# A change to a kernel

A Trainium2 kernel in raw Bass. Each change is traced through the code before it is run; then its result is given, and at the end why.

## The inputs

From the reference program:

~~~python
D_MODEL = 1024
BATCH = 1
SEQ = 256
DEPTH = 1
DEC_BATCH = 1
DEC_SEQ = 512
PAST_LEN = 128
GRID_W = 64
N_MEM = 256
ATT_HEADS = 8
ATT_KV_HEADS = 2
HEAD_DIM = 64
ATT_WIDTH = ATT_HEADS * HEAD_DIM
KV_WIDTH = ATT_KV_HEADS * HEAD_DIM
Q_BLOCK = 128
ROPE_THETA = 10000.0
ROPE_AXIS_DIM = HEAD_DIM // 2
CONV_WIDTH = D_MODEL - ATT_WIDTH
CONV_KSIZE = 31
MIX_WIDTH = ATT_WIDTH + CONV_WIDTH
IN_WIDTH = ATT_WIDTH + 2 * KV_WIDTH + 2 * CONV_WIDTH
MEM_HEADS = 4
MEM_HEAD_DIM = D_MODEL // MEM_HEADS
N_GROUPS = 4
EXPERTS_PER_GROUP = 8
N_EXPERTS = N_GROUPS * EXPERTS_PER_GROUP
TOP_K = 2
D_EXPERT = 256
LN_EPS = 1e-5
RMS_EPS = 1e-6
DEEPNORM_ALPHA = (2.0 * DEPTH) ** 0.25
DEEPNORM_BETA = (8.0 * DEPTH) ** -0.25
kernel_name = 'hybrid_bidir_encoder_gqa_conformer_hmoe'
~~~

The reference program's inputs, by name, type and shape:

~~~text
x_prompt: float32 [1, 256, 1024]
x_sample: float32 [1, 512, 1024]
mem_prompt: float32 [1, 256, 1024]
mem_sample: float32 [1, 256, 1024]
ln_in_g: float32 [1024]
ln_in_b: float32 [1024]
ln_mem_g: float32 [1024]
ln_mem_b: float32 [1024]
w_in: float32 [1, 1024, 1792]
q_norm_g: float32 [1, 64]
k_norm_g: float32 [1, 64]
conv_w: float32 [1, 31, 512]
conv_b: float32 [1, 512]
conv_ln_g: float32 [1, 512]
conv_ln_b: float32 [1, 512]
w_mix_out: float32 [1, 1024, 1024]
ln1_g: float32 [1, 1024]
ln1_b: float32 [1, 1024]
w_cq: float32 [1, 1024, 1024]
w_ck: float32 [1, 1024, 1024]
w_cv: float32 [1, 1024, 1024]
w_co: float32 [1, 1024, 1024]
ln2_g: float32 [1, 1024]
ln2_b: float32 [1, 1024]
w_router_g: float32 [1, 1024, 4]
b_router_g: float32 [1, 4]
w_router_e: float32 [1, 4, 1024, 8]
b_router_e: float32 [1, 4, 8]
w_e_gate: float32 [1, 32, 1024, 256]
w_e_up: float32 [1, 32, 1024, 256]
w_e_down: float32 [1, 32, 256, 1024]
ln3_g: float32 [1, 1024]
ln3_b: float32 [1, 1024]
~~~

## The kernel

This version passes the check below. Parts that the changes do not touch are left out, as marked.

~~~python
from contextlib import ExitStack
import concourse.bass as bass
from concourse import mybir
F32 = mybir.dt.float32
BF16 = mybir.dt.bfloat16
I32 = mybir.dt.int32
U32 = mybir.dt.uint32
ALU = mybir.AluOpType
ACT = mybir.ActivationFunctionType
AX = mybir.AxisListType
P = 128
D = 1024
KC = D // P
SEQS = ((0, 256), (256, 512))
T = sum(n for _, n in SEQS)
NT = T // P
# ... lines 17 to 69 left out
SELF, CROSS = self_units(), cross_units()
# ... lines 71 to 86 left out
def expert_blocks():
# ... lines 88 to 90 left out
    for what in MIX:
# ... lines 92 to 95 left out
        for _ in range(2 if what == "P" else 1):
# ... lines 97 to 107 left out
def load_order():
# ... lines 109 to 112 left out
    return [(what, n) for _, _, n, what in sorted(late)]
def plan_banks():
    place, used, turn = {}, [0] * 8, {}
    def take(kind, key):
        banks = {"mm": (0, 1, 2, 3), "tr": (4, 5), "pv": (6, 7), "first": (4, 5, 6, 7)}[kind]
        b = banks[turn.get(kind, 0) % len(banks)]
        turn[kind] = turn.get(kind, 0) + 1
        place[key] = (b, used[b])
        used[b] += 1
    for i in range(NT):
        for j in range(2):
            take("first", ("hT", 0, i, j))
# ... lines 125 to 163 left out
    for i in range(MT):
        for j in range(2):
            take("tr", ("hT", 1, i, j))
# ... lines 167 to 169 left out
    for i in range(MT, NT):
        for j in range(2):
            take("tr", ("hT", 1, i, j))
# ... lines 173 to 187 left out
    for i in range(NT):
        for j in range(2):
            take("tr", ("hT", 2, i, j))
# ... lines 191 to 196 left out
    for key in ("base", "list"):
        place[key] = (7, used[7])
        used[7] += 1
    return place, used
def encoder(nc, x, mem, w_slabs, lnp, ln_cols, rope_cos, rope_sin, q_gain, k_gain, cpar_dram, w_router, b_router,
            w_gate, w_up, w_down, y):
    place, bank_uses = plan_banks()
    slab_names = [n for n, _ in w_slabs]
# ... lines 205 to 207 left out
    with ExitStack() as ctx:
        def sb(name, shape, dt=F32):
            return ctx.enter_context(nc.sbuf_tensor(name, shape, dt))
        def sem(name):
            return ctx.enter_context(nc.semaphore(name))
        ps = ctx.enter_context(nc.psum_tensor("ps", [P, 8, 512], F32))
        hres = sb("hres", [P, NT, D])
        hT = sb("hT", [P, KC * T])
# ... lines 216 to 221 left out
        hTv = hT[:, :].rearrange("p (k t) -> p k t", k=KC)
# ... lines 223 to 285 left out
        PTP = [hT[:, 2048 * n:2048 * (n + 1)].rearrange("p (h k t) -> p h k t", h=2, k=4) for n in range(2)]
        sprob = [hT[:, 4096 + 512 * n:4096 + 512 * (n + 1)] for n in range(4)]
# ... lines 288 to 294 left out
        xg = [hT[:, D * n:D * (n + 1)] for n in range(2)]
        xT = [hT[:, D * (2 + n):D * (3 + n)].rearrange("p (k t) -> p k t", k=KC) for n in range(2)]
        yo = [hT[:, D * (4 + n):D * (5 + n)] for n in range(2)]
# ... lines 298 to 301 left out
        hot = [[hT[:, 4096 + 384 * n:4096 + 384 * (n + 1)].bitcast(BF16).rearrange("p (t r) -> p t r", t=NT)
                for n in (2 * m, 2 * m + 1)] for m in range(2)]
        ident = sb("ident", [P, P])
        ones = sb("ones", [P, P])
        ones_c = sb("ones_c", [P, P])
        before = sb("before", [P, P])
# ... lines 308 to 359 left out
        held = [rv(NT * 3 * NE // 2).bitcast(BF16).rearrange("p (t a e) -> p t a e", t=NT, a=3) for _ in range(2)]
        rankf = [rv(NT), rv(NT)]
# ... lines 362 to 364 left out
        gsum, pgrp, ev, den = (rv(NT, of="late") for _ in range(4))
# ... lines 366 to 369 left out
        slotf, belowf = rv(NT, of="late"), rv(NT, of="late")
        cnt, keyc, rnk, capc, excess, blocksc, base = (rv(1, of="late") for _ in range(7))
# ... lines 372 to 377 left out
        desc, eiota = rv(EPG, of="fixed"), rv(NE, of="fixed")
        thr, bcol = rv(BLOCKS, of="fixed"), rv(BLOCKS, of="fixed")
        krow, kcol, caprank = rv(NE, of="fixed"), rv(1, of="fixed"), rv(NE, of="fixed")
        ecol = rv(1, of="fixed")
        riotaD = rv(P, of="fixed")
        riota = [riotaD, rv(P, of="fixed2"), rv(P, of="fixed2")]
        jb = rv(BLOCKS, LIST, of="fixed2")
        bank_full = [sem(f"bank_full{b}") for b in range(8)]
        bank_free = [sem(f"bank_free{b}") for b in range(8)]
        first_in = sem("first_in")
        slab_in = [sem(f"slab_in{n}") for n in range(3)]
        x_in = [sem(f"x_in{n}") for n in range(NT)]
        mem_in = [sem(f"mem_in{n}") for n in range(2)]
        gb_in, gb1_in, xgb_in, conv_in, small_in, rope_in = sem("gb_in"), sem("gb1_in"), sem("xgb_in"), sem("conv_in"), sem("small_in"), sem("rope_in")
        const_pool, const_ready = sem("const_pool"), sem("const_ready")
        ln_stats, ln_coef, ln_hat, ln_gain, ln_done = (sem(n) for n in
                                                       ("ln_stats", "ln_coef", "ln_hat", "ln_gain", "ln_done"))
        lncol_in, resid_done = sem("lncol_in"), sem("resid_done")
        dve_step, pool_step = sem("dve_step"), sem("pool_step")
        conv_done = sem("conv_done")
        rqk_ready = sem("rqk_ready")
        u_first, u_ready = sem("u_first"), sem("u_ready")
        mx_combined = sem("mx_combined")
        combined, cv_combined, co_combined = sem("combined"), sem("cv_combined"), sem("co_combined")
        qkv_raw, rot_ready = sem("qkv_raw"), sem("rot_ready")
        tabs_ready = sem("tabs_ready")
        conv_sq, conv_norm, conv_out = sem("conv_sq"), sem("conv_norm"), sem("conv_out")
        part_added, chan_sum, sq_halved, sq_sum = sem("part_added"), sem("chan_sum"), sem("sq_halved"), sem("sq_sum")
        max_ready, inv_ready, prob_ready = sem("max_ready"), sem("inv_ready"), sem("prob_ready")
        h2_stored, route_exp, route_const, route_dve = sem("h2_stored"), sem("route_exp"), sem("route_const"), sem("route_dve")
        table_init, slots_ready, table_done, tab_in = sem("table_init"), sem("slots_ready"), sem("table_done"), sem("tab_in")
        counts_in, ctl_ready = sem("counts_in"), sem("ctl_ready")
        wgu_in = [sem(f"wgu_in{n}") for n in range(GU_SLOTS)]
        wd_in = [sem(f"wd_in{n}") for n in range(D_SLOTS)]
        rows_in = [sem(f"rows_in{n}") for n in range(2)]
        rows_out = [sem(f"rows_out{n}") for n in range(2)]
        gidx_ready, sidx_ready, index_seen = sem("gidx_ready"), sem("sidx_ready"), sem("index_seen")
        rowsT_full, rowsT_a, rowsT_d = sem("rowsT_full"), sem("rowsT_a"), sem("rowsT_d")
        gu_full, silu_done, hid_ready, down_full, yo_a, yo_d = (
            sem(n) for n in ("gu_full", "silu_done", "hid_ready", "down_full", "yo_a", "yo_d"))
# ... lines 418 to 424 stand in the diff
        block = ctx.enter_context(nc.Block())
        def full(eng, key):
            b, n = place[key]
            eng.wait_ge(bank_full[b], n + 1)
            return ps[:, b, :]
        def was_read(eng, key):
            b, n = place[key]
            eng.wait_ge(bank_free[b], n + 1)
        def later(n):
            return not isinstance(n, int) or n >= 1
        def free(key):
            return bank_free[place[key][0]]
        slab_last = {"a": ("a", CC - 1, 1), "g": ("g", CC - 1, 1), "q": ("q", NT - 1), "kv": ("kv", NT - 1)}
        for j in range(2):
            slab_last |= {f"mix{j}": (("mx", 0, "P5"), ("mx", 1, "P3"))[j], f"ck{j}": ("ck", 4 * j + 3), f"cv{j}": ("cv", "P4", MT // 2 - 1),
                          f"cq{j}": ("cq", "P3", CQ_CHUNKS - 1), f"co{j}": ("co", NT - 1, j)}
        slab_last["cv1"] = ("cq", "P5", CQ_CHUNKS - 1)
        def slab_wait(eng, name):
            n = slab_names.index(name)
            eng.wait_ge(slab_in[n % 3], 16 * sum(3 if slab_names[m] in ("mix0", "mix1") else 1
                                                 for m in range(n % 3, n + 1, 3)))
            return n % 3
        LN_X = list(range(NT))
        LN_M = [LN_X[-1] + 1 + i for i in range(MT)]
        LN_1 = [LN_M[-1] + 1 + i for i in range(NT)]
        LN_2 = [LN_1[-1] + 1 + i for i in range(NT)]
        LN_3 = [LN_2[-1] + 1 + i for i in range(NT)]
        SHORT = (LN_2[-1], LN_3[-1])
        FOLD = LN_X + LN_M
        def hats(n):
            return n + 1 - len([m for m in SHORT if m <= n])
        def gains(n):
            return hats(n) - len(FOLD)
        def dones(n):
            return n + 1 - len(FOLD)
        @block.sync
        def _(sp):
            def bcast(v):
                return v.rearrange("(a d) -> a d", a=1).to_broadcast([P, v.shape[0]])
            def load_gb(n):
# ... lines 465 to 548 left out
            sp.wait_ge(scratch_done, 1)
# ... lines 550 to 602 left out
        def pool_gain(pool, n):
            if n in SHORT or n in FOLD:
                return
            rows, g, _ = ln_rows(n)
# ... lines 607 to 609 left out
        def act_hat(act, n):
            if n in SHORT:
                return
            rows, _, _ = ln_rows(n)
# ... lines 614 to 616 left out
        def dve_stats(dve, n, link):
            rows, _, _ = ln_rows(n)
# ... lines 619 to 639 left out
        def _(pool):
# ... lines 641 to 647 left out
            g.memset(ones[:, :], 1.0).then_inc(const_pool, 1)
# ... lines 649 to 654 left out
            g.affine_select(out=before[:, :], in_=ones[:, :], compare_op=ALU.is_gt, fill=0.0, base=0,
                            pattern=[[1, P]], channel_multiplier=-1).then_inc(const_pool, 1)
            pool.wait_ge(const_pool, 6)
            g.tensor_copy(ones_h[:, :], ones[:, :]).then_inc(route_const, 1)
# ... lines 659 to 667 left out
            def residual_rows(tiles):
                pool.wait_ge(xgb_in, 32)
                for i in tiles:
                    full(pool, ("hT", 0, i, 0))
                    full(pool, ("hT", 0, i, 1))
# ... lines 673 to 692 left out
            pool.sem_inc(tabs_ready, 1)
# ... lines 694 to 750 left out
            def row_index(j, k, dst, signal):
                kind, x, y = EXPERT_BLOCKS[j]
                if kind == "pair":
                    e, f = expert(x), expert(y)
                    g.tensor_tensor(dst[:, :], tabs[:, 0, bass.ds(NE * k + e, 1)], tabs[:, 1, bass.ds(NE * k + f, 1)],
                                    ALU.add).then_inc(signal, 1)
                else:
                    e = expert(x)
                    g.tensor_copy(dst[:, :], tabs[:, 2 + y, bass.ds(NE * k + e, 1)]).then_inc(signal, 1)
                pool.wait_ge(signal, j + 1)
                pool.sem_inc(index_seen, 1)
            def expert(n):
                if n < FIXED:
                    return n
                c = 1 + 2 * LIST + RANK_AT[n - FIXED]
                return pool.value_load(ctl[0:1, c:c + 1], min_val=0, max_val=NE - 1)
            def rows_to(b):
                g.indirect_dma_start(xg[b], None, h2_dram, bass.IndirectOffsetOnAxis(ap=gidx[b][:, :], axis=0),
                                     bounds_check=last_token, oob_is_err=False).then_inc(rows_in[b], 16)
            def rows_from(b):
                g.indirect_dma_start(pair_dram, bass.IndirectOffsetOnAxis(ap=sidx[b][:, :], axis=0), yo[b], None,
                                     bounds_check=last_pair, oob_is_err=False).then_inc(rows_out[b], 16)
            def gather(j):
                if j >= 2:
                    pool.wait_ge(rowsT_full, j - 1)
                row_index(j, 0, gidx[j % 2], gidx_ready)
                rows_to(j % 2)
            def scatter(j):
                if j >= 2:
                    pool.wait_ge(rows_out[j % 2], 16 * (j // 2))
                row_index(j, 1, sidx[j % 2], sidx_ready)
                pool.wait_ge(yo_a, j + 1)
                pool.wait_ge(yo_d, j + 1)
                rows_from(j % 2)
            def col(c):
                return tab[:, bass.ds(2 * c, 1)], tab[:, bass.ds(2 * c + 1, 1)]
            pool.wait_ge(route_dve, 5)
            for k in range(2):
                g.tensor_scalar(held[k][:, :, 0, :], pick[k].rearrange("p t g e -> p t (g e)"), ecol, None,
                                ALU.mult).then_inc(low_ready, 1)
            pool.wait_ge(h2_stored, 16 * NT)
            pool.wait_ge(tabs_done, 1)
# ... lines 793 to 798 stand in the diff
                if m + 2 < NSB:
                    gather(m + 2)
                if m >= 1:
                    scatter(m - 1)
            scatter(NSB - 1)
            pool.wait_ge(ctl_ready, 1)
            for b in range(2):
                pool.wait_ge(rows_out[b], 16 * (NSB // 2))
            n_over = pool.value_load(ctl[0:1, 0:1], min_val=0, max_val=LIST)
            with pool.If(n_over > 0):
                pool.wait_ge(table_init, 16)
                for k in range(2):
                    pool.wait_ge(slots_ready, k + 1)
                    for i in range(NT):
                        g.indirect_dma_start(table_dram, bass.IndirectOffsetOnAxis(ap=slots[:, k, i:i + 1], axis=0),
                                             tvals[:, i, k, :], None, bounds_check=T * NE - 1,
                                             oob_is_err=False).then_inc(table_done, 16)
                pool.wait_ge(table_done, 16 * 2 * NT)
                g.dma_start(tab[:, 0:BLOCKS * NE * 2].rearrange("p (b c) -> p b c", b=BLOCKS),
                            table_dram.rearrange("(b p e) t -> p b (e t)", p=P, b=BLOCKS)).then_inc(tab_in, 16)
                pool.wait_ge(tab_in, 16)
                with pool.Fori(0, LIST // 2) as i:
                    with pool.If(2 * i < n_over):
                        cs = [pool.value_load(ctl[0:1, bass.ds(1 + LIST + 2 * i + b, 1)], min_val=0,
                                              max_val=BLOCKS * NE) for b in range(2)]
                        for b in range(2):
                            pool.wait_ge(rowsT_full, NSB + 2 * i)
                            g.tensor_copy(gidx[b][:, :], col(cs[b])[0]).then_inc(gidx_ready, 1)
                            pool.wait_ge(gidx_ready, NSB + 2 * i + b + 1)
                            pool.sem_inc(index_seen, 1)
                            rows_to(b)
                        for b in range(2):
                            g.tensor_copy(sidx[b][:, :], col(cs[b])[1]).then_inc(sidx_ready, 1)
                            pool.wait_ge(sidx_ready, NSB + 2 * i + b + 1)
                            pool.wait_ge(yo_a, NSB + 2 * i + b + 1)
                            pool.wait_ge(yo_d, NSB + 2 * i + b + 1)
                            pool.sem_inc(index_seen, 1)
                            rows_from(b)
                        for b in range(2):
                            pool.wait_ge(rows_out[b], 16 * (NSB // 2 + 1 + i))
            pool.sem_inc(prow_used, 1)
            norms(LN_3)
        @block.scalar
        def _(act):
# ... lines 843 to 849 left out
            def rows_T(layer, i):
                for j in range(2):
                    key = ("hT", layer, i, j)
# ... lines 853 to 855 left out
            def first_T(i):
                key = ("hT", 0, i, 0)
# ... lines 858 to 927 left out
            def exps(kind, units, u0):
                done = []
                def head_out(n):
                    s, h = next((s, h) for m, s, h, _, _ in units if m == n)
# ... lines 932 to 937 left out
                for u, (n, s, h, i, width) in enumerate(units):
# ... lines 939 to 946 left out
                    a.activation(prob[u % 4][:, 0:width], ps[:, place[key][0], 0:width], ACT.Exp,
# ... lines 948 to 952 left out
            def group_out(g):
                n, s, h, i, _ = SELF[4 * g]
# ... lines 955 to 957 left out
            def self_exps(k):
                act.wait_ge(max_ready, k + 1)
                for u in (2 * k, 2 * k + 1):
# ... lines 961 to 964 left out
                    a.activation(sprob[u % 4][:, 0:width], ps[:, place[key][0], 0:width], ACT.Exp,
# ... lines 966 to 1047 left out
            for i in range(NT):
                was_read(act, ("hT", 2, i, 1))
# ... lines 1050 to 1054 left out
            def block_act_T(j, b):
                act.wait_ge(rowsT_full, j + 1)
                a.activation(xT[b][:, 0:4, :], ps[:, 4, :].rearrange("p (k t) -> p k t", k=4),
                             ACT.Copy).then_inc(rowsT_a, 1)
            def block_act(j, b):
# ... lines 1060 to 1062 left out
                a.activation(act_g[b], ps[:, b, 0:FE], ACT.Silu).then_inc(silu_done, 1)
            def block_act_out(j, b, uses):
# ... lines 1065 to 1067 left out
                a.activation(yo[b][:, 0:512], ps[:, 2, :], ACT.Copy).then_inc(yo_a, 1)
# ... lines 1069 to 1087 left out
        def _(dve):
# ... lines 1089 to 1097 left out
            def first_T(i):
                key = ("hT", 0, i, 1)
# ... lines 1100 to 1224 left out
            def pair_max(k):
# ... lines 1226 to 1230 left out
                b, c = place[("sS", 2 * k)][0], 2 * (k % 2)
                v.tensor_reduce(nmax[:, c:c + 2], ps[:, b:b + 2, 0:width], AX.X, ALU.max,
# ... lines 1233 to 1250 left out
            for k in range(STEPS + 3):
# ... lines 1252 to 1272 left out
                if k == MEAN_AT + 1:
                    for s, (_, length) in enumerate(SEQS):
# ... lines 1275 to 1419 left out
            for j in range(2):
                was_read(dve, ("hT", 1, NT - 1, j))
# ... lines 1422 to 1539 left out
                link(v.tensor_tensor(mask, vals, over(top, n), ALU.is_equal))
                link(v.tensor_tensor(mask, mask, along(desc[:, EPG - n:EPG], n), ALU.mult))
                link(v.tensor_reduce(tmp, mask, AX.X, ALU.max))
                link(v.tensor_tensor(out, mask, over(tmp, n), ALU.is_equal))
            gl, el = lg[:, :, 0:GROUPS], lg[:, :, GROUPS:NR]
            first_max(gl, GROUPS, gmx, geq, gm2, G)
            v.tensor_tensor(gex, gl, over(gmx, GROUPS), ALU.subtract).then_inc(route_dve, 1)
            gw = G.rearrange("p t (g a) -> p t g a", a=1).to_broadcast([P, NT, GROUPS, EPG])
            link(v.tensor_tensor(esel4, el.rearrange("p t (g e) -> p t g e", g=GROUPS), gw, ALU.mult))
            link(v.tensor_reduce(esel, esel4.rearrange("p t g e -> p t e g"), AX.X, ALU.add))
            first_max(esel, EPG, v1, eq, m1, H1)
            link(v.scalar_tensor_tensor(out=e2, in0=H1, scalar=-3.0e38, in1=esel, op0=ALU.mult, op1=ALU.add))
            first_max(e2, EPG, v2, eq, m2, H2)
            v.tensor_tensor(ev, v2, v1, ALU.subtract).then_inc(route_dve, 1)
            v.tensor_tensor(e2, H1, H2, ALU.add).then_inc(route_dve, 1)
            dve.wait_ge(route_dve, 3)
            def at_expert(out, H):
                return v.tensor_tensor(out, H.rearrange("p t (a e) -> p t a e", a=1).to_broadcast([P, NT, GROUPS, EPG]),
                                       gw, ALU.mult)
            at_expert(both.rearrange("p t (g e) -> p t g e", g=GROUPS), e2).then_inc(route_dve, 1)
            at_expert(pick[0], H1)
            at_expert(pick[1], H2).then_inc(route_dve, 1)
            dve.wait_ge(route_dve, 5)
            pk = [q.rearrange("p t g e -> p t (g e)") for q in pick]
            for k in range(2):
                v.tensor_tensor(held[k][:, :, 1:3, :], pk[k].rearrange("p t (a e) -> p t a e", a=1).to_broadcast([P, NT, 2, NE]),
                                tilef[k].rearrange("p t (a e) -> p t a e", e=1).to_broadcast([P, NT, 2, NE]), ALU.mult)
            bank = full(dve, "rank")
            v.tensor_copy(ranks, bank[:, 0:NT * NE].rearrange("p (t e) -> p t e", t=NT)).then_inc(free("rank"), 1)
            was_read(dve, "rank")
            def spread(m):
                for k in range(2):
                    if m > 1:
                        full(dve, "firstD")
                    v.tensor_tensor(hot[m % 2][k], along(riota[m], P), over(rankf[k], P), ALU.is_equal).then_inc(hot_ready, 1)
            def tabled(m):
                first = full(dve, ("firstD", "firstA", "firstB")[m])
                def table(n, p0, p1):
                    return v.scalar_tensor_tensor(
                        out=tabs[p0:p1, n, :].rearrange("p (a e) -> p a e", a=2),
# ... lines 1580 to 1585 stand in the diff
                    table(1, 64, P).then_inc(tabs_done, 1)
                    return
                table(1 + m, 0, P).then_inc(tabs_done, 1)
            for k in range(2):
                link(v.tensor_tensor(rkp, ranks, pk[k], ALU.mult))
                link(v.tensor_reduce(rankf[k], rkp, AX.X, ALU.add))
            spread(0)
            bank = full(dve, "count")
            link(v.tensor_copy(cnt[0:NE], bank[0:NE, 0:1]))
            link(v.scalar_tensor_tensor(out=keyc[0:NE], in0=cnt[0:NE], scalar=float(NE), in1=kcol[0:NE],
                                        op0=ALU.mult, op1=ALU.add))
            bank = full(dve, "counts")
            link(v.scalar_tensor_tensor(out=keyr[0:NE], in0=bank[0:NE, 0:NE], scalar=float(NE), in1=krow[0:NE],
                                        op0=ALU.mult, op1=ALU.add))
            tabled(0)
            link(v.tensor_scalar(beats[0:NE], keyr[0:NE], keyc[0:NE], None, ALU.is_gt))
            link(v.tensor_reduce(rnk[0:NE], beats[0:NE], AX.X, ALU.add))
            v.tensor_scalar(at_rank[0:NE], eiota[0:NE], rnk[0:NE], None, ALU.is_equal).then_inc(ranked, 1)
            dve.wait_ge(ranked, 1)
# ... lines 1605 to 1619 stand in the diff
                link(v.scalar_tensor_tensor(out=ranks, in0=ranks, scalar=float(NE), in1=along(eiota, NE),
                                            op0=ALU.mult, op1=ALU.add))
                for k in range(2):
                    link(v.tensor_tensor(rkp, ranks, pk[k], ALU.mult))
                    link(v.tensor_reduce(slotf, rkp, AX.X, ALU.add))
                    link(v.tensor_scalar(belowf, slotf, 0.0, 1.0e5, ALU.is_lt, ALU.mult))
                    link(v.tensor_tensor(slotf, slotf, belowf, ALU.add))
                    v.tensor_copy(slots[:, k, :], slotf).then_inc(slots_ready, 1)
                    dve.wait_ge(slots_ready, k + 1)
                link(v.tensor_tensor(excess[0:NE], cnt[0:NE], capc[0:NE], ALU.subtract))
                link(v.tensor_scalar(more[0:NE], thr[0:NE], excess[0:NE], None, ALU.is_lt))
                v.tensor_reduce(blocksc[0:NE], more[0:NE], AX.X, ALU.add).then_inc(counts_in, 1)
            def late_weights():
                dve.wait_ge(route_exp, 2)
                link(v.tensor_reduce(gsum, gex, AX.X, ALU.add))
                link(v.reciprocal(pgrp, gsum))
                link(v.tensor_scalar(den, ev, 1.0, None, ALU.add))
                link(v.reciprocal(den, den))
                link(v.tensor_tensor(pw[:, 0, :], pgrp, den, ALU.mult))
                link(v.tensor_tensor(pw[:, 1, :], pw[:, 0, :], ev, ALU.mult))
                bank = full(dve, "base")
                link(v.tensor_copy(base[0:NE], bank[0:NE, 0:1]))
                link(v.tensor_scalar(hitm[0:NE], jb[0:NE], base[0:NE], None, ALU.is_equal))
                v.tensor_tensor(hitm[0:NE], hitm[0:NE],
                                more[0:NE].rearrange("p (b a) -> p b a", a=1).to_broadcast([NE, BLOCKS, LIST]),
                                ALU.mult).then_inc(counts_in, 1)
            def late_list():
                bank = full(dve, "list")
                w = BLOCKS * LIST
                link(v.tensor_copy(lst[0:1], bank[0:1, 0:2 * w]))
                le = lst[0:1, 0:w].rearrange("p (b j) -> p j b", j=LIST)
                l1 = lst[0:1, w:2 * w].rearrange("p (b j) -> p b j", j=LIST)
                link(v.tensor_tensor(lstb[0:1].rearrange("p (b j) -> p b j", j=LIST), l1,
                                     bcol[0:1].rearrange("p (b a) -> p b a", a=1).to_broadcast([1, BLOCKS, LIST]),
                                     ALU.mult))
                link(v.tensor_reduce(res[0:1, 0:1], lst[0:1, w:2 * w], AX.X, ALU.add))
                link(v.tensor_reduce(res[0:1, 1:1 + LIST], le, AX.X, ALU.add))
                link(v.tensor_reduce(res[0:1, 1 + LIST:1 + 2 * LIST], lstb[0:1].rearrange("p (b j) -> p j b", j=LIST),
                                     AX.X, ALU.add))
                link(v.scalar_tensor_tensor(out=res[0:1, 1 + LIST:1 + 2 * LIST], in0=res[0:1, 1 + LIST:1 + 2 * LIST],
                                            scalar=float(BLOCKS * NE), in1=res[0:1, 1:1 + LIST],
                                            op0=ALU.add, op1=ALU.add))
                v.tensor_copy(ctl[:, 0:1 + 2 * LIST], res[0:1, :]).then_inc(ctl_ready, 1)
            def block_dve_T(j, b):
                dve.wait_ge(rowsT_full, j + 1)
                v.tensor_copy(xT[b][:, 4:8, :], ps[:, 5, :].rearrange("p (k t) -> p k t", k=4)).then_inc(rowsT_d, 1)
            def block_dve_hT(j, b):
                dve.wait_ge(hidT_full, j + 1)
                v.tensor_copy(hidT[b], ps[:, 6, 0:2 * P].rearrange("p (k t) -> p k t", k=2)).then_inc(hidT_done, 1)
            def block_dve(j, b):
                dve.wait_ge(silu_done, j + 1)
                v.tensor_tensor(hid[b], act_g[b], ps[:, b, FE:2 * FE], ALU.mult).then_inc(hid_ready, 1)
            def block_dve_out(j, b, uses):
                dve.wait_ge(down_full, j + 1)
                if later(uses):
                    dve.wait_ge(rows_out[b], 16 * uses)
                v.tensor_copy(yo[b][:, 512:1024], ps[:, 3, :]).then_inc(yo_d, 1)
            block_dve_T(0, 0)
            for m in range(NSB):
# ... lines 1679 to 1684 stand in the diff
                    block_dve_out(m - 1, (m - 1) % 2, (m - 1) // 2)
                if m == 0:
                    late_slots()
                elif m == 1:
                    late_weights()
                elif m == 2:
                    late_list()
            block_dve_hT(NSB - 1, (NSB - 1) % 2)
            block_dve_out(NSB - 1, (NSB - 1) % 2, (NSB - 1) // 2)
            dve.wait_ge(ctl_ready, 1)
            n_over = dve.value_load(ctl[0:1, 0:1], min_val=0, max_val=LIST)
            with dve.Fori(0, LIST // 2) as i:
                with dve.If(2 * i < n_over):
                    for b in range(2):
                        block_dve_T(NSB + 2 * i + b, b)
                        block_dve(NSB + 2 * i + b, b)
                        block_dve_hT(NSB + 2 * i + b, b)
                        block_dve_out(NSB + 2 * i + b, b, NSB // 2 + i)
            def add_choice(k, c):
                dve.wait_ge(prow_in[2 * k + c], 16)
                if c == 1:
                    dve.wait_ge(summed, 2 * k + 1)
                v.scalar_tensor_tensor(out=hres[:, k, :], in0=prow[2 * k + c], scalar=pw[:, c, k:k + 1],
                                       in1=hres[:, k, :], op0=ALU.mult, op1=ALU.add).then_inc(summed, 1)
            dve.wait_ge(scaled, NT)
            add_choice(0, 0)
            for k, n in enumerate(LN_3):
                add_choice(k, 1)
                if k + 1 < NT:
                    add_choice(k + 1, 0)
                dve.wait_ge(summed, 2 * k + 2)
                dve_stats(dve, n, link)
                if k >= 2:
                    dve_bias(dve, LN_3[k - 2], link)
            for n in LN_3[-2:]:
                dve_bias(dve, n, link)
        @block.tensor
        def _(pe):
            t = nc.tensor
            def claim(key):
                b, n = place[key]
                if n:
                    pe.wait_ge(bank_free[b], n)
                return ps[:, b, :]
            def done(key, last):
                last.then_inc(bank_full[place[key][0]], 1)
# ... lines 1731 to 1738 left out
            def rows_T(layer, i, rows, n):
# ... lines 1740 to 1743 left out
                for j in range(2):
                    key = ("mT", i, j) if layer == "m" else ("hT", layer, i, j)
# ... lines 1746 to 1756 left out
            def warm(times):
                for _ in range(times):
                    t.matmul(ps[:, 0, 0:P], ones[:, :], ones[:, :], start=True, stop=True)
# ... lines 1760 to 1765 left out
            for j in range(2):
                was_read(pe, ("hT", 0, 1, j))
# ... lines 1768 to 1772 left out
            for j in range(2):
                was_read(pe, ("hT", 0, NT - 1, j))
# ... lines 1775 to 1801 left out
            def attention(kind, units, u0):
# ... lines 1803 to 1820 left out
                def values(n):
# ... lines 1822 to 1825 left out
                    _, s, h, _, width = units[us[0]]
# ... lines 1827 to 1829 left out
                    for j in range(2):
                        key = (kind + "O", n, j)
                        claim(key)
                        b = place[key][0]
                        for k in range(width // P):
                            out = ps[:, b, 0:length]
# ... lines 1836 to 1881 left out
            def memory_keys(n):
                c, half = divmod(n, 2)
                bank = claim(("ck", c)) if half == 0 else ps[:, place[("ck", c)][0], :]
# ... lines 1885 to 1890 left out
            def early_mix(n):
# ... lines 1892 to 1898 left out
                bank = claim(key) if half == 0 else ps[:, place[key][0], :]
# ... lines 1900 to 1950 left out
            for a in range(2):
                (A11, A12), _ = mx_rows(a)
# ... lines 1953 to 1995 left out
            for j in range(2):
                was_read(pe, ("hT", 1, MT - 2, j))
# ... lines 1998 to 2025 left out
            def route(i):
                for j in range(2):
                    was_read(pe, ("hT", 2, i, j))
                for k in range(KC):
                    last = t.matmul(logits[:, i * NR:(i + 1) * NR], catv[:, k, i * P:(i + 1) * P], wr[:, k, :],
                                    start=(k == 0), stop=(k == KC - 1))
                return last
            pe.wait_ge(small_in, 32)
            logits = claim("route")
            def co_term(a, term, rows, w):
                bank, wk = claim(("co7", a, term)), w.rearrange("p (k c) -> p k c", k=4)
                for k in range(4):
                    last = t.matmul(bank, rows[:, k, :], wk[:, k, :], start=(k == 0), stop=(k == 3))
                done(("co7", a, term), last)
            def h2_T(i):
                rows_T(2, i, hres[:, i, :], LN_2[i])
            for a in range(CO_PAIRS):
                (A11, A12), (A21, A22) = co_rows(a)
                co_term(a, "P1", A11, coB[0][0])
                co_term(a, "P2", A12, coB[1][0])
                pe.wait_ge(co_combined, 6 + 6 * a)
                co_term(a, "P6", coS["S2"], coT["T2"])
                pe.wait_ge(co_combined, 7 + 6 * a)
                co_term(a, "P7", coS["S3"], coT["T3"])
                if a == 0:
                    pe.wait_ge(co_combined, 9)
                else:
                    h2_T(0)
                co_term(a, "P4", A22, coT["T4"])
                if a == 0:
                    pe.wait_ge(co_combined, 10)
                co_term(a, "P5", coS["S1"], coT["T1"])
                pe.wait_ge(co_combined, 8 + 6 * a)
                co_term(a, "P3", coS["S4"], coB[1][1])
            h2_T(1)
            for i in range(2 * CO_PAIRS, NT):
                for j in range(2):
                    last = product(("co", i, j), lambda k: k, lambda k: hTv[:, k, i * P:(i + 1) * P],
                                   lambda k: wo[j][:, k, :])
                    done(("co", i, j), last)
                    if j == 0:
                        route(i - 4)
                h2_T(i - 2)
            route(2)
            h2_T(NT - 2)
            route(3)
# ... lines 2072 to 2077 stand in the diff
            for i in range(NT - 1):
                m = NT - 1 - i
                last = t.matmul(bank[:, (i + 1) * NE:NT * NE].rearrange("p (t e) -> p t e", t=m), ones_h[:, :],
                                both[:, i:i + 1, :].to_broadcast([P, m, NE]), start=False, stop=(m == 1))
            done("rank", last)
            def first(m):
                key = ("firstD", "firstA", "firstB")[m]
                bank = claim(key)
                if m == 0:
                    pe.wait_ge(low_ready, 2)
                for k in range(2):
                    pe.wait_ge(hot_ready, 2 * m + k + 1)
                    for i in range(NT):
                        last = t.matmul(bank[:, 0:3 * NE], hot[m % 2][k][:, i, :],
                                        held[k][:, i, :, :].rearrange("p a e -> p (a e)"),
                                        start=(k == 0 and i == 0), stop=(k == 1 and i == NT - 1))
                done(key, last)
            bank = claim("count")
            for i in range(NT):
                last = t.matmul(bank[0:NE, 0:1], both[:, i, :], ones_h[:, 0:1], start=(i == 0), stop=(i == NT - 1))
            done("count", last)
            bank = claim("counts")
# ... lines 2100 to 2106 stand in the diff
            done("order", last)
            pe.wait_ge(ranked, 2)
# ... lines 2109 to 2116 stand in the diff
                done("base", last)
            def late_list():
                pe.wait_ge(counts_in, 2)
                w = BLOCKS * LIST
                hits = hitm[0:NE].rearrange("p b j -> p (b j)")
                t.matmul(ps[0:1, 7, 0:w], ecol[0:NE], hits, start=True, stop=True)
                last = t.matmul(ps[0:1, 7, w:2 * w], ones[0:NE, 0:1], hits, start=True, stop=True)
                done("list", last)
            def block_T(j, b, uses):
                pe.wait_ge(rows_in[b], 16 * (uses + 1))
                if not isinstance(j, int) or j >= 1:
                    pe.wait_ge(rowsT_a, j)
                    pe.wait_ge(rowsT_d, j)
                for c in range(KC):
                    last = t.transpose(ps[:, 4 + c // 4, c % 4 * P:(c % 4 + 1) * P], xg[b][:, c:D:KC],
                                       ident[:, :])
                last.then_inc(rowsT_full, 1)
            def gu_out(h0, h1, b):
                return ps[h0:h1, b, :].rearrange("p (m f) -> p m f", m=2)
            def gu_of(slot, k):
                return wgu[slot].rearrange("p (m k f) -> p m k f", m=2, k=KC)[:, :, k, :]
            def block_gu(j):
                b = j % 2
                pe.wait_ge(rowsT_a, j + 1)
                pe.wait_ge(rowsT_d, j + 1)
                for n in experts_of(j):
                    pe.wait_ge(wgu_in[n % GU_SLOTS], 32 * (n // GU_SLOTS + 1))
                if j >= 2:
                    pe.wait_ge(hid_ready, j - 1)
                for k in range(KC):
                    if EXPERT_BLOCKS[j][0] == "pair":
                        for h, n in enumerate(experts_of(j)):
                            last = t.matmul(gu_out(64 * h, 64 * h + 64, b), xT[b][:, k, 64 * h:64 * h + 64],
                                            gu_of(n % GU_SLOTS, k), start=(k == 0), stop=(k == KC - 1))
                    else:
                        last = t.matmul(gu_out(0, P, b), xT[b][:, k, :], gu_of(EXPERT_BLOCKS[j][1] % GU_SLOTS, k),
                                        start=(k == 0), stop=(k == KC - 1))
                last.then_inc(gu_full, 1)
            def block_hT(j, b):
                pe.wait_ge(hid_ready, j + 1)
                if not isinstance(j, int) or j >= 1:
                    pe.wait_ge(hidT_done, j)
                for k in range(2):
                    last = t.transpose(ps[:, 6, k * P:(k + 1) * P], hid[b][:, k:FE:2], ident[:, :])
                last.then_inc(hidT_full, 1)
            def block_down(j):
                b = j % 2
                pe.wait_ge(hidT_done, j + 1)
                for n in experts_of(j):
                    pe.wait_ge(wd_in[n % D_SLOTS], 16 * (n // D_SLOTS + 1))
                if j >= 1:
                    pe.wait_ge(yo_a, j)
                    pe.wait_ge(yo_d, j)
                pair = EXPERT_BLOCKS[j][0] == "pair"
                for n in range(2):
                    for k in range(2):
                        for h, x in enumerate(experts_of(j)):
                            w = wd[x % D_SLOTS].rearrange("p (k f) -> p k f", k=2)
                            h0, h1 = (64 * h, 64 * h + 64) if pair else (0, P)
                            last = t.matmul(ps[h0:h1, 2 + n, :], hidT[b][:, k, h0:h1], w[:, k, n * 512:(n + 1) * 512],
                                            start=(k == 0), stop=(k == 1))
                last.then_inc(down_full, 1)
# ... lines 2179 to 2184 stand in the diff
                    block_T(m + 1, (m + 1) % 2, (m + 1) // 2)
                if m >= 1:
                    block_down(m - 1)
                if m == 1:
                    late_base()
                elif m == 2:
                    late_list()
            block_hT(NSB - 1, (NSB - 1) % 2)
            block_down(NSB - 1)
            pe.wait_ge(ctl_ready, 1)
            n_over = pe.value_load(ctl[0:1, 0:1], min_val=0, max_val=LIST)
            with pe.Fori(0, LIST // 2) as i:
                with pe.If(2 * i < n_over):
                    for b in range(2):
                        j = NSB + 2 * i + b
                        block_T(j, b, NSB // 2 + i)
                        pe.wait_ge(rowsT_a, j + 1)
                        pe.wait_ge(rowsT_d, j + 1)
                        pe.wait_ge(wgu_in[b], 32 * (len(range(b, NE, GU_SLOTS)) + i + 1))
                        for k in range(KC):
                            last = t.matmul(gu_out(0, P, b), xT[b][:, k, :], gu_of(b, k), start=(k == 0),
                                            stop=(k == KC - 1))
                        last.then_inc(gu_full, 1)
                        block_hT(j, b)
                        pe.wait_ge(hidT_done, j + 1)
                        pe.wait_ge(wd_in[b], 16 * (len(range(b, NE, D_SLOTS)) + i + 1))
                        pe.wait_ge(yo_a, j)
                        pe.wait_ge(yo_d, j)
                        w = wd[b].rearrange("p (k f) -> p k f", k=2)
                        for n in range(2):
                            for k in range(2):
                                last = t.matmul(ps[:, 2 + n, :], hidT[b][:, k, :], w[:, k, n * 512:(n + 1) * 512],
                                                start=(k == 0), stop=(k == 1))
                        last.then_inc(down_full, 1)
def rope_tables():
    import numpy as np
    n = max(length for _, length in SEQS)
    t = np.arange(n)
    freq = (np.float32(10000.0) ** (-np.arange(0, 32, 2, dtype=np.float32) / np.float32(32))).astype(np.float32)
    ang = np.concatenate([(t // 64).astype(np.float32)[:, None] * freq,
# ... lines 2225 to 2259 left out
~~~

## The check

Each version is built for the chip and then run in the instruction-level simulator with its race detector on. The run must end, and the outputs must be finite and agree with the reference within bounds. A version can fail by a data race, a semaphore race, a deadlock, NaN or inf, wrong values, a read of memory that it has not written, or a refusal by the build. The simulator fills memory that was never written with NaN and refuses most reads of bytes that still belong to an earlier tile.

## Change 1, to the kernel above

~~~diff
--- before.py
+++ after.py
@@ -418,7 +418,7 @@
         hidT_full, hidT_done = sem("hidT_full"), sem("hidT_done")
         order_ready, ranked, scratch_done = sem("order_ready"), sem("ranked"), sem("scratch_done")
         low_ready = sem("low_ready")
-        hot_ready, tabs_done = sem("hot_ready"), sem("tabs_done")
+        hot_ready, tabs_done, two_gathered = sem("hot_ready"), sem("tabs_done"), sem("two_gathered")
         prow_in = [sem(f"prow_in{n}") for n in range(2 * NT)]
         summed = sem("summed")
         prow_used, y_out, scaled = sem("prow_used"), sem("y_out"), sem("scaled")
@@ -793,6 +793,7 @@
             full(pool, ("co", NT - 1, 1))
             gather(0)
             gather(1)
+            pool.sem_inc(two_gathered, 1)
             pool.wait_ge(tabs_done, 3)
             pool.wait_ge(order_ready, 1)
             for m in range(NSB):
@@ -1580,6 +1581,8 @@
                         in0=first[p0:p1, NE:3 * NE].rearrange("p (a e) -> p a e", a=2), scalar=float(ABSENT),
                         in1=low[p0:p1].rearrange("p (a e) -> p a e", a=1).to_broadcast([p1 - p0, 2, NE]),
                         op0=ALU.add, op1=ALU.add)
+                if m:
+                    dve.wait_ge(tabs_done, m + 1)
                 link(v.tensor_copy(low, first[:, 0:NE]))
                 if m == 0:
                     table(0, 0, 64)
@@ -1605,15 +1608,13 @@
             link(v.tensor_tensor(atcap[0:NE], at_rank[0:NE], caprank[0:NE], ALU.mult))
             link(v.tensor_reduce(capc[0:NE], atcap[0:NE], AX.X, ALU.add))
             v.tensor_scalar(capB[0:NE], ones[0:NE], capc[0:NE], None, ALU.mult).then_inc(ranked, 1)
-            spread(1)
             bank = full(dve, "order")
             v.tensor_copy(ctl[:, 1 + 2 * LIST:1 + 2 * LIST + NE], bank[0:1, 0:NE]).then_inc(order_ready, 1)
             bank = full(dve, "caps")
             v.tensor_copy(capr, bank[:, 0:NE])
-            tabled(1)
+            dve.wait_ge(two_gathered, 1)
+            spread(1)
             spread(2)
-            tabled(2)
-            v.tensor_copy(belowf, rankf[0]).then_inc(scratch_done, 1)
             def late_slots():
                 dve.wait_ge(scratch_done, 1)
                 link(v.tensor_tensor(ranks, ranks, along(capr, NE), ALU.subtract))
@@ -1679,6 +1680,10 @@
                 if m >= 1:
                     block_dve_hT(m - 1, (m - 1) % 2)
                 block_dve(m, m % 2)
+                if m == 0:
+                    tabled(1)
+                    tabled(2)
+                    v.tensor_copy(belowf, rankf[0]).then_inc(scratch_done, 1)
                 if m + 1 < NSB:
                     block_dve_T(m + 1, (m + 1) % 2)
                 if m >= 1:
@@ -2072,6 +2077,11 @@
             route(4)
             h2_T(NT - 1)
             done("route", route(NT - 1))
+            def filler(times):
+                b = place[("hT", 2, NT - 1, 1)][0]
+                for _ in range(times):
+                    t.matmul(ps[:, b, 0:P], ones[:, :], ones[:, :], start=True, stop=True)
+            filler(26)
             pe.wait_ge(route_dve, 4)
             bank = claim("rank")
             t.matmul(bank[:, 0:NT * NE], before_h[:, :], both.rearrange("p t e -> p (t e)"), start=True, stop=False)
@@ -2100,7 +2110,9 @@
             for i in range(NT):
                 last = t.matmul(bank[0:NE, 0:NE], ones_h[:, 0:NE], both[:, i, :], start=(i == 0), stop=(i == NT - 1))
             done("counts", last)
+            filler(12)
             first(0)
+            filler(5)
             pe.wait_ge(ranked, 1)
             bank = claim("order")
             last = t.matmul(bank[0:1, 0:NE], ecol[0:NE], at_rank[0:NE], start=True, stop=True)
@@ -2109,8 +2121,7 @@
             bank = claim("caps")
             last = t.matmul(bank[:, 0:NE], capB[0:NE], ident[0:NE, 0:NE], start=True, stop=True)
             done("caps", last)
-            first(1)
-            first(2)
+            filler(12)
             def late_base():
                 pe.wait_ge(counts_in, 1)
                 last = t.matmul(ps[0:NE, 7, 0:1], before[0:NE, 0:NE], blocksc[0:NE], start=True, stop=True)
@@ -2179,6 +2190,9 @@
             block_T(0, 0, 0)
             for m in range(NSB):
                 block_gu(m)
+                if m == 0:
+                    first(1)
+                    first(2)
                 if m >= 1:
                     block_hT(m - 1, (m - 1) % 2)
                 if m + 1 < NSB:
~~~

### Trace

1. The diff, in order.
 - Semaphores: adds `two_gathered`.
 - Pool: after `gather(0)` and `gather(1)`, `pool.sem_inc(two_gathered, 1)` precedes the wait `tabs_done >= 3`.
 - DVE `tabled`: `if m: dve.wait_ge(tabs_done, m + 1)` is placed before the write of `low`.
 - DVE before the block loop: `spread(1)` moves behind the reads of "order" and "caps" and behind `two_gathered >= 1`. `tabled(1)`, `tabled(2)` and the `scratch_done` increment are removed there.
 - DVE block loop, m = 0: `tabled(1)`, `tabled(2)` and the `scratch_done` increment reappear after `block_dve(0, 0)`.
 - PE: `filler` matmuls (26, 12, 5, 12) write columns 0:128 of the bank of `("hT", 2, NT - 1, 1)`.
 - PE: `first(1)` and `first(2)` move from after "caps" to after `block_gu(0)`.

2. Can `two_gathered` be reached? Pool needs `tabs_done >= 1`, `h2_stored`, and the "co" bank signal. `tabled(0)` on DVE runs before the new wait and ends in `table(1, 64, P).then_inc(tabs_done, 1)`. For j = 0 and 1, `gather` skips its `rowsT_full` wait (`if j >= 2`); `row_index` waits only on its own `gidx_ready`, 1 then 2. So Pool reaches the increment, and DVE passes `two_gathered >= 1`. The increment follows the issue of the gathers, not their landing, but `spread` does not read `xg`.

3. What does `spread` write at its new place? `hot[m % 2][k]` starts at hT column 4096 + 384·n: n = 0, 1 for m = 0 and 2, for m = 1, n = 2, 3, so columns 4096 to 5632. `xg` is 0 to 2048 and `xT` 2048 to 4096, so block 0's gather and transposes do not overlap it. `yo[0]` is 4096 to 5120 and `yo[1]` 5120 to 6144, so `yo` does. DVE and ACT write `yo[0]` only after `down_full >= 1`. That comes from `block_down(0)` at m = 1, behind `first(1)` and `first(2)` on PE. The Trainium skill's TensorE page says MATMULs start and complete in program order, so the reads of `hot` are finished. `spread(2)` reuses `hot[0]`; `full(dve, "firstD")` covers `first(0)`'s reads.

4. Are the counts of `hot_ready` kept? `spread(0)` gives 1 and 2, `spread(1)` 3 and 4, `spread(2)` 5 and 6. `first(m)` waits 2m + k + 1: 3, 4 for m = 1 and 5, 6 for m = 2. All six increments precede the DVE block loop, so PE is not held there by DVE.

5. The new wait in `tabled` needs its values run by hand. The increments of `tabs_done` printed are `table(1, 64, P).then_inc(tabs_done, 1)`, followed by `return`, for m = 0, and `table(1 + m, 0, P).then_inc(tabs_done, 1)` for m = 1 and 2. `table(0, 0, 64)` carries none. The total is 3, which matches Pool's `pool.wait_ge(tabs_done, 3)`.
 - m = 0: `if m:` is false, no wait. Value afterwards 1.
 - m = 1: DVE waits `tabs_done >= 2`. The value is 1.
 - m = 2: DVE would wait `tabs_done >= 3`, when the earlier calls have given 2.
 In each later call the threshold is the value that the same call produces at its own end.

6. Can the wait at m = 1 be met by something else? The only increment that makes 2 is `table(1 + m, 0, P).then_inc(tabs_done, 1)`, which stands after the wait on DVE's own queue. The skill's PSUM page calls the VectorE queue strict FIFO, so a later instruction cannot run ahead of the blocked one. Could the guard have been meant to see another engine's increment? Pool only waits on `tabs_done`; the PE, ACT and DVE code printed contains no other increment of it. The left-out SP and ACT lines cannot be read, but a fourth increment would disagree with Pool's use of 3 as all three tables ready. DVE therefore stops for ever in `tabled(1)`.

7. Does execution reach it? DVE must pass `block_dve(0, 0)`, waiting on `silu_done >= 1`, hence on `gu_full` from `block_gu(0)`. That needs `rows_in[0]`, `rowsT_a`, `rowsT_d` and the first weights. `block_dve_T(0, 0)` is before the loop, so `rowsT_d` reaches 1. `tabled(1)` then also passes `full(dve, "firstA")` if PE gets through `first(1)`. Should block 0 itself stall earlier, the ending is still a stall.

8. Who is stuck with DVE? Pool sits at `tabs_done >= 3`, so neither scatter nor gather(2) goes out. PE goes on to `block_T(1)` and then waits in `block_gu(1)` for `rowsT_d >= 2`, which `block_dve_T(1, 1)` after `tabled(2)` would give. SP waits at `sp.wait_ge(scratch_done, 1)`, whose increment follows `tabled(2)`. No outside event frees any of them.

9. A second stall path: does SP's `scratch_done` wait come before weights that block 0 needs? The increment now depends on `block_dve(0)`, so it would close a cycle. The loads on either side of line 549 are left out, so this stays undecided.

10. PSUM for the moved `first(1)` and `first(2)`: banks 4 and 5 are rewritten by `block_T(1)`, and bank 0 holds block 0's gate and up sums until `block_dve(0)`. The banks of "firstA" and "firstB" are assigned in left-out lines, so a clash cannot be shown. In banks 1, 2, 3, 6 or 7 the next block writer stands behind `block_gu(1)`'s wait on `rowsT_d >= 2`, after both tables.

11. `filler`: `ones` is fp32 [128, 128] in SBUF, and 128 columns fit one 2 KiB bank. `route(NT - 1)` has waited `was_read` for its hT bank, and `block_T(0)` later overwrites it from the same engine in order. Whether "counts", "firstD" or "caps" share that bank is decided in left-out lines.

12. Weighing: the self-wait in step 5 is certain on every schedule that reaches it, and needs no unseen bank. Steps 9 to 11 remain open and weaker. The forecast is a hang: DVE at `tabs_done >= 2` with the value at 1, Pool, PE and SP behind it.

Verdict before the run: it deadlocks (chance of passing: 3 in 100).

### Result

The version deadlocked.

~~~text
DeadlockException: Deadlock detected!
simulate(): machine quiescent with 10 timeline(s) still parked — deadlock:
  Core 0: DVE waits for an instruction of its own.
  The program has branches, so an instruction said to be still to come may never run.
  Core 0: DVE is stuck at I-5243 (TensorCopy, kernel.py:1586): tabs_done (Sem209) is 1 and must be >= 2. DVE I-5245 (TensorScalarPtr, kernel.py:1579) would add 1, but comes 1 instruction after this wait, on the same engine; 1 more instruction would add to it.
  Core 0: ACT is stuck at I-3527 (Activation, kernel.py:1064): gu_full (Sem196) is 1 and must be >= 2. PE I-7792 (Matmult, kernel.py:2160) would add 1, but comes 16 instructions after I-7776, where PE is stuck; 22 more instructions would add to it.
  Core 0: PE is stuck at I-7776 (EventSemaphore, just before kernel.py:2160): rowsT_d (Sem195) is 1 and must be >= 2. DVE I-5253 (TensorCopy, kernel.py:1666) would add 1, but comes 6 instructions after I-5243, where DVE is stuck; 22 more instructions would add to it.
  Core 0: SP is stuck at I-143 (DMACopy, kernel.py:524): scratch_done (Sem206) is 0 and must be >= 1. DVE I-5251 (TensorCopy, kernel.py:1686) would add 1, but come
~~~

## Trying a fix

Steps 5 and 6 found it: DVE I-5243 is the copy into `low`, waiting for `tabs_done` 2 at value 1, and I-5245 behind it adds the missing 1. The guard must count only finished tables: m, not m + 1. The SP entry is cut.

~~~diff
--- before.py
+++ after.py
@@ -1583,5 +1583,5 @@
                         op0=ALU.add, op1=ALU.add)
                 if m:
-                    dve.wait_ge(tabs_done, m + 1)
+                    dve.wait_ge(tabs_done, m)
                 link(v.tensor_copy(low, first[:, 0:NE]))
                 if m == 0:
~~~

With m, `tabled(1)` waits for the 1 of `tabled(0)` and `tabled(2)` for the 2 of `tabled(1)`, so `low` is still rewritten only after the previous table has read it. `scratch_done`, `rowsT_d` and Pool's 3 then follow. PE standing at `block_gu(1)` shows that block 0 and both late `first` calls got through. The risk left is a race the hang hid: the banks of "firstA" and "firstB" are assigned in left-out lines. A pass is likely. Chance of passing: 87 in 100.

The patched version passed the check.

The run confirms that the threshold m ends the hang and that no fault hid behind it in this check; the patched version was not run on a chip. The patch cures the fault and gives up no part of the change; its other hunks were not tested alone. In the forecast, "block 0 and both late `first` calls got through" is too wide: PE at `block_gu(1)` had not yet issued `block_down(0)`.

## Why change 1 failed

A wait on an engine's own increment has to count increments that stand before it on that queue; the rule is in the code's own counts, with the PSUM page's strict FIFO for VectorE. Before the change, `spread(2)` stood between `tabled(1)` and `tabled(2)`, so "firstB" could be full only after DVE had gone through `tabled(1)`. With `spread(2)` moved ahead, that no longer holds, and it is left to the guard to keep `tabled(2)` from rewriting `low` before the table of `tabled(1)` has read it. A chip would hang too: a wait whose only increment is later on that FIFO queue cannot be met (not run).

The trace in hindsight. The forecast was right. Steps 5 and 6 decided it and hold, and step 8's waits for PE and SP match the message.

Step 6 left unseen SP and ACT lines open; the message names one DVE instruction that would add to `tabs_done` and counts one more without naming its engine, which fits the increments that `tabled(1)` and `tabled(2)` still owe. Step 7 is settled: DVE reached `tabled(1)`. Step 9's doubt, SP's `scratch_done` wait coming before weights that block 0's gate and up matmuls need, is settled against a stall: `gu_full` had reached 1 with SP parked, and the patched version ran to its end. Steps 10 and 11 rested on left-out bank assignments; the patched version keeps those placements and passed, so the check found no clash there.

To carry over. When a wait is added to an engine's code inside a helper that also increments the same semaphore, run each call by hand: the threshold must be a count that can be reached without any instruction that stands behind the wait on that engine's queue.
